# A change to a kernel

A Trainium2 kernel in Tile for eight cores. Each change is traced through the code before it is run; then its result is given, and at the end why.

## The inputs

From the reference program:

~~~python
D_MODEL = 2048
BATCH = 1
SEQ = 512
DEPTH = 1
PLE_DIM = 256
SG_HEADS = 4
SG_HEAD_DIM = 128
SG_WIDTH = SG_HEADS * SG_HEAD_DIM
SG_CHUNK = 128
SC_GROUPS = 4
SC_GROUP_DIM = 128
SC_WIDTH = SC_GROUPS * SC_GROUP_DIM
SC_KERNEL = 3
GDN_HEADS = 8
GDN_HEAD_DIM = 128
GDN_WIDTH = GDN_HEADS * GDN_HEAD_DIM
GDN_CONV = 4
GDN_CHUNK = 64
MIX_WIDTH = SG_WIDTH + SC_WIDTH + GDN_WIDTH
D_FF = 4 * D_MODEL
EPS = 1e-6
IN_SIZES = (2 * SG_WIDTH, 3 * SC_WIDTH, 3 * GDN_WIDTH, GDN_WIDTH, GDN_HEADS, GDN_HEADS)
IN_COLS = int(sum(IN_SIZES))
IN_SPLITS = [int(s) for s in np.cumsum(IN_SIZES)[:-1]]
kernel_name = "hybrid_sgu_shortconv_gdn_block"
_first_inputs = setup_float32
_narrow_inputs = setup_float32
~~~

The reference program's inputs, by name, type and shape, before any split over the cores:

~~~text
x: bfloat16 [1, 512, 2048]
p: bfloat16 [1, 1, 512, 256]
norm_mix: bfloat16 [1, 2048]
w_in: bfloat16 [1, 2048, 6672]
sg_ln_g: bfloat16 [1, 512]
sg_ln_b: bfloat16 [1, 512]
sg_w: bfloat16 [1, 4, 128, 128]
sg_b: bfloat16 [1, 4, 128]
sc_conv: bfloat16 [1, 3, 512]
gdn_conv: bfloat16 [1, 4, 3072]
gdn_a_log: bfloat16 [1, 8]
gdn_dt_bias: bfloat16 [1, 8]
gdn_norm: bfloat16 [1, 128]
out_norm_a: bfloat16 [1, 512]
out_norm_b: bfloat16 [1, 512]
w_o: bfloat16 [1, 2048, 2048]
norm_ffn: bfloat16 [1, 2048]
w_ff1: bfloat16 [1, 2048, 8192]
w_ff2: bfloat16 [1, 8192, 2048]
norm_ple: bfloat16 [1, 2048]
w_ple_gate: bfloat16 [1, 2048, 2048]
w_ple_proj: bfloat16 [1, 256, 2048]
norm_final: bfloat16 [2048]
~~~

## The kernel

This version passes the check below. Parts that the changes do not touch are left out, as marked.

~~~python
import math
from collections import deque
import numpy as np
import ml_dtypes
from concourse import mybir, bass
BF = mybir.dt.bfloat16
F32 = mybir.dt.float32
OP = mybir.AluOpType
AF = mybir.ActivationFunctionType
G8 = [list(range(8))]
ALL = ("core_a", "core_b", "hbm")
PAIR = ("core_a", "core_b")
EPS = 1e-6
def input_shard_spec():
    return {
        "sg_ln_g": (None, PAIR),
        "sg_ln_b": (None, PAIR),
        "sg_w": (None, PAIR, None, None),
        "sg_b": (None, PAIR, None),
        "sc_conv": (None, None, PAIR),
        "gdn_a_log": (None, ALL),
        "gdn_dt_bias": (None, ALL),
# ... lines 23 to 29 left out
R_SC, R_GN, R_OA, R_OB, R_SB, R_NF, R_PLE, R_B = 0, 3, 4, 5, 6, 7, 9, 25
def constants():
    i = np.arange(128)
    I, J = i[:, None], i[None, :]
    c = {}
    c["ident"] = (I == J).astype(np.float32)
    c["ident2"] = c["ident"]
    for s in range(7):
        c["m%d" % s] = ((I >> (s + 1) == J >> (s + 1)) & ((I >> s) & 1 == 1) & ((J >> s) & 1 == 0)).astype(np.float32)
    c["tril"] = (J <= I).astype(np.float32)
    c["triu"] = (I <= J).astype(np.float32)
    c["pair"] = (I % 32 == J % 32).astype(np.float32)
    c["up"] = np.where(J > I, 1e30, 0).astype(np.float32)
    names = list(c)
    return names, np.stack([c[n] for n in names], 1).astype(ml_dtypes.bfloat16)
def kernel(tc, ins, outs):
    nc = tc.nc
    out = outs[0]
    PE, DV, AC, PO, SP = nc.tensor, nc.vector, nc.scalar, nc.gpsimd, nc.sync
    pid = SP.partition_id()
    pidv = DV.partition_id()
    pidp = PO.partition_id()
    pida = AC.partition_id()
    with tc.sbuf_pool(name="big", bufs=1) as big, tc.sbuf_pool(name="sb", bufs=1) as sb, tc.psum_pool(name="ps", bufs=1) as pp:
        BANKS = {"A": (0, 2), "B": (2, 4), "C": (6, 2)}
        def bank(name, tag, dt=F32):
            first, n = BANKS[tag]
            return pp.tile([128, 512 if dt == F32 else 1024], dt, name=name, tag=tag, bufs=n, offset=first * 2048)
        def one_bank(name, i):
            return pp.tile([128, 512], F32, name=name, offset=i * 2048)
        def st(shape, dt, name, **kw):
            return sb.tile(shape, dt, name=name, **kw)
        def at(off, shape, name, dt=BF, **kw):
            return big.tile(shape, dt, name=name, offset=off, **kw)
        def after(waiter, earlier):
            tc.add_manual_dep(waiter.ins, earlier.ins.name, mybir.DependencyInfo(mybir.DependencyClass.Sync, mybir.DependencyReason.DATA), reason="paced load")
        onesb = st([128, 128], BF, "onesb")
        DV.memset(onesb[:], 1.0)
        onec = st([128, 1], F32, "onec")
# ... lines 69 to 78 left out
        def keep_busy(n):
            for _ in range(n):
                PE.matmul(dumb[:], lhsT=dum[:, 0:128], rhs=dum[:], start=True, stop=True)
        with tc.manual_schedule(engines={mybir.EngineType.PE, mybir.EngineType.Activation, mybir.EngineType.DVE, mybir.EngineType.Pool}):
            keep_busy(10)
            cn, cb = constants()
            cbd = nc.inline_tensor(cb, "cbd")
# ... lines 86 to 94 left out
            C = {n: cbt[:, j - 2, :] for j, n in enumerate(cn) if j >= 2}
# ... lines 96 to 98 left out
            def wload(off, col, n, name, dyn):
                t = at(off, [128, 16, n], name)
                SP.dma_start(out=t[:], in_=wbig[:, :, bass.ds(col + dyn * n, n)])
                return t
            w_ab = st([128, 16, 16], BF, "w_ab")
            SP.dma_start(out=w_ab[:], in_=wbig[:, :, 6656:6672])
            wk = at(32896, [128, 16, 128], "wk")
            for hf in range(2):
                SP.dma_start(out=wk[:, hf * 8:hf * 8 + 8, :], in_=wbig[:, hf * 8:hf * 8 + 8, bass.ds(3584 + pid * 128, 128)])
            SP.dma_start(out=cbt[:], in_=cbd[:, 2:, :])
            SP.dma_start(out=prmG[:], in_=ins["gdn_conv"][0].rearrange("j (s h c) -> j s h c", s=3, h=8)[:, :, bass.ds(pid, 1), :].rearrange("j s o c -> j s (o c)"))
            wv = wload(32896 + 8192, 4608, 128, "wv", pid)
            wq = wload(32896 + 4096, 2560, 128, "wq", pid)
            hp = pid // 2
            wz = wload(32896 + 12288, 5632, 128, "wz", pid)
            wsg = at(49280, [128, 16, 2, 128], "wsg")
            for j in range(2):
                SP.dma_start(out=wsg[:, :, j, :], in_=wbig[:, :, bass.ds(512 * j + hp * 128, 128)])
            wsc = at(65792, [128, 16, 3, 128], "wsc")
            for j in (1, 2, 0):
# ... lines 119 to 124 left out
            def load_ff1(i):
                return SP.dma_start(out=wf1[i][:], in_=ins["w_ff1"][0].rearrange("(k p) c -> p k c", p=128)[:, :, i * 256:(i + 1) * 256])
# ... lines 127 to 150 left out
            def rsq(o, i):
                PO.tensor_tensor(out=o, in0=i, in1=mhalf[:, 0:o.shape[-1]], op=OP.pow)
            def param_cols(prm, n, name, tag="A"):
                b = bank(name + "b", tag, BF)
                PE.transpose(b[:, 0:n], prm[:], ident[0:n, 0:n])
                t = st([128, n], F32, name)
                DV.tensor_copy(out=t[:], in_=b[:, 0:n])
                return t
# ... lines 159 to 163 left out
            for i in range(4):
# ... lines 165 to 172 left out
                for j in (0, 1, 3, 2):
                    for t in range(4):
                        PE.matmul(ssb[:, t:t + 1], lhsT=sqx[:, 4 * i + j, t * 128:(t + 1) * 128], rhs=onesb[:, 0:1], start=False, stop=(i == 3 and j == 2 and t == 3))
                keep_busy(4 if i < 3 else 1)
            ab = bank("ab", "C")
            def ab_mm(i):
                for k in range(16):
                    PE.matmul(ab[:, i * 16:i * 16 + 16], lhsT=xnT[:, k, 2 + i * 128:2 + i * 128 + 128], rhs=w_ab[:, k, :], start=(k == 0), stop=(k == 15))
            for i in range(4):
                ab_mm(i)
            sst = st([128, 4], F32, "sst")
            DV.tensor_scalar(out=sst[:], in0=ssb[:, 0:4], scalar1=1.0 / 2048, scalar2=EPS, op0=OP.mult, op1=OP.add)
            rx = st([128, 4], F32, "rx")
            rsq(rx[:], sst[:])
            sgw_raw = st([128, 128], BF, "sgw_raw")
            PO.dma_start(out=sgw_raw[:], in_=ins["sg_w"][0, 0])
# ... lines 189 to 196 left out
            th_ = (pidp % 2) * 256
            def xh_copy(q):
                AC.copy(out=xh[:, q * 4:q * 4 + 4, :], in_=xnT[:, q * 4:q * 4 + 4, bass.ds(tha, 258)])
            xh_copy(0)
            xh_copy(1)
            def rows_diag(r, n):
                dd = at(147712, [128, 4, 128], "rsd", tag="rsd", bufs=2)
                for c in range(n):
                    DV.tensor_scalar(out=dd[:, c, :], in0=ident, scalar1=r[:, c:c + 1], scalar2=None, op0=OP.mult)
                return dd
            def rows_mm(dd, n, name, tag):
                w = bank(name + "rw", tag)
                for c in range(n):
                    PE.matmul(w[:, c * 128:(c + 1) * 128], lhsT=onesb[:], rhs=dd[:, c, :], start=True, stop=True)
                return w
            def sum_cols(sq, n, name, tag):
                b = bank(name + "ss", tag)
                for c in range(n):
                    PE.matmul(b[:, c:c + 1], lhsT=sq[:, c * 128:(c + 1) * 128], rhs=onesb[:, 0:1], start=True, stop=True)
                return b[:, 0:n]
            dgc = st([128, 15, 128], BF, "dgc")
            rdx = rows_diag(rx, 4)
            abv = ab[:, 0:64].rearrange("p (i c) -> p i c", c=16)
            av = st([128, 4], F32, "av")
            bv = st([128, 4], F32, "bv")
            DV.tensor_tensor(out=av[:].unsqueeze(2), in0=abv[:, :, bass.ds(pidv, 1)], in1=rx[:].unsqueeze(2), op=OP.mult)
            DV.tensor_scalar(out=av[:], in0=av[:], scalar1=dtb[:, 0:1], scalar2=None, op0=OP.add)
            na = st([128, 4], F32, "na")
            DV.scalar_tensor_tensor(out=na[:], in0=av[:], scalar=-1.0, in1=av[:], op0=OP.mult, op1=OP.min)
            DV.tensor_tensor(out=bv[:].unsqueeze(2), in0=abv[:, :, bass.ds(pidv + 8, 1)], in1=rx[:].unsqueeze(2), op=OP.mult)
            ea = st([128, 4], F32, "ea")
            AC.activation(out=ea[:], in_=na[:], func=AF.Exp)
            la = st([128, 4], F32, "la")
            AC.activation(out=la[:], in_=ea[:], func=AF.Ln, bias=onec[:])
            spv = st([128, 4], F32, "spv")
            DV.scalar_tensor_tensor(out=spv[:], in0=av[:], scalar=0.0, in1=la[:], op0=OP.max, op1=OP.add)
            gv = st([128, 4], F32, "gv")
            DV.tensor_scalar(out=gv[:], in0=spv[:], scalar1=eal[:], scalar2=-1.0, op0=OP.mult, op1=OP.mult)
            todo = deque()
            owed = [0.0]
            def fill(us):
                owed[0] += us
                while todo and owed[0] > 0:
                    cost, f = todo.popleft()
                    owed[0] -= cost
                    f()
                if not todo:
                    owed[0] = 0.0
            def need(key):
                while key not in V:
                    fill(0.01 - owed[0])
            def later(cost, f):
                todo.append((cost, f))
            V = {}
            def mm_job(name, n_mm, cost, mm, tag="A"):
                def step(i):
                    def f():
                        if i == 0:
                            V[name] = bank(name, tag)
                        mm(V[name], i)
                    return f
                return [(cost, step(i)) for i in range(n_mm)]
            def proj_job(w, name):
                return mm_job(name, 16, 0.263, lambda b, k: PE.matmul(b[:], lhsT=w[:, k, :], rhs=xnT[:, k, 2:514], start=(k == 0), stop=(k == 15)))
            def silu2(y, name):
                th = at(143616, [128, 512], "th", tag="th", bufs=2)
                AC.activation(out=th[:], in_=y, func=AF.Tanh, scale=0.5)
                o = st([128, 512], BF, name)
                DV.scalar_tensor_tensor(out=o[:], in0=th[:], scalar=1.0, in1=y, op0=OP.add, op1=OP.mult)
                return o
            def pre_(name):
                pre = st([128, 515], BF, "pre", tag="pre", bufs=2)
                DV.memset(pre[:, 0:3], 0.0)
                DV.tensor_tensor(out=pre[:, 3:515], in0=V[name + "p"][:], in1=rrow[:, 2:514], op=OP.mult)
                V[name + "pre"] = pre
            def cv_(s, name):
                pre = V[name + "pre"]
                cv = bank(name + "cv", "A")
                for j in range(4):
                    PE.matmul(cv[:], lhsT=dgc[:, 4 * s + j, :], rhs=pre[:, j:j + 512], start=(j == 0), stop=(j == 3))
                V[name + "2"] = silu2(cv[:], name + "2")
            def sq_(name):
                sq = at(145664, [128, 512], "sq", tag="sq", bufs=2)
                AC.activation(out=sq[:], in_=V[name + "2"][:], func=AF.Square)
                V[name + "sq"] = sq
            def tok(src, name, tag):
                b = bank(name, tag, BF)
                for c in range(4):
                    PE.transpose(b[:, c * 128:(c + 1) * 128], src[:, c * 128:(c + 1) * 128], ident)
                return b[:, 0:512].rearrange("p (c d) -> p c d", c=4)
            def bc(col):
                return col.unsqueeze(2).broadcast_to([128, 4, 128])
            CH = [slice(c * 128, (c + 1) * 128) for c in range(4)]
# ... lines 290 to 299 left out
            def vt_():
                vt = tok(V["v2"], "vt", "C")
                DV.tensor_tensor(out=vk[:, :, 0:128], in0=vt, in1=bc(V["hbr"][:]), op=OP.mult)
                V["vt"] = vt
            def q_ss():
                b = sum_cols(V["qsq"][:], 4, "q", "C")
                bq = st([128, 4], F32, "bq")
                DV.tensor_scalar(out=bq[:], in0=b, scalar1=4 * EPS, scalar2=128 * EPS, op0=OP.add, op1=OP.mult)
                V["bq"] = bq
            def own():
                rh = st([128, 258], BF, "rh")
                PO.tensor_copy(out=rh[:], in_=rrow[:, bass.ds(th_, 258)])
                rh2 = st([128, 258], BF, "rh2")
                PO.tensor_tensor(out=rh2[:], in0=rh[:], in1=rh[:], op=OP.mult)
                rxh = st([128, 2], F32, "rxh")
                PO.tensor_copy(out=rxh[:], in_=rx[:, bass.ds((pidp % 2) * 2, 2)])
                V.update(rh=rh, rh2=rh2, rxh=rxh)
            def uv_mm(b, i):
                n, k = i // 16, i % 16
                PE.matmul(b[:, n * 256:(n + 1) * 256], lhsT=xh[:, k, 2 + n * 128:2 + n * 128 + 128], rhs=wsg[:, k, :, :].rearrange("p a b -> p (a b)"), start=(k == 0), stop=(k == 15))
            def qk_():
                qn = V["q2"]
                qe = at(134400, [128, 512], "qe")
# ... lines 323 to 335 left out
            ujob = mm_job("uv", 32, 0.132, uv_mm)
            def params_b():
                V["pcB"] = param_cols(prmB, R_B, "pcB", "C")
                for j in range(3):
                    PO.tensor_scalar(out=dgc[:, 12 + j, :], in0=ident, scalar1=V["pcB"][:, R_SC + j:R_SC + j + 1], scalar2=None, op0=OP.mult)
                sgm = st([128, 128], BF, "sgm")
                PO.tensor_tensor(out=sgm[:], in0=sgw_raw[:], in1=C["tril"], op=OP.mult)
                V["sgm"] = sgm
            def z_():
                zs = st([128, 512], BF, "zs")
                DV.tensor_tensor(out=zs[:], in0=V["zb"][:], in1=rrow[:, 2:514], op=OP.mult)
                z2 = silu2(zs[:], "z2")
                zg = at(137472, [128, 512], "zg")
                DV.tensor_scalar(out=zg[:], in0=z2[:], scalar1=V["pcB"][:, R_GN:R_GN + 1], scalar2=0.5, op0=OP.mult, op1=OP.mult)
                V["zg"] = zg
            def sgw_t():
                b = bank("sgwT", "C", BF)
                PE.transpose(b[:, 0:128], V["sgm"][:], ident)
                sgwT = st([128, 128], BF, "sgwT")
                AC.copy(out=sgwT[:], in_=b[:, 0:128])
                V["sgwT"] = sgwT
# ... lines 357 to 367 left out
            ysc = st([128, 256], BF, "ysc")
            def g_a():
                uv = V["uv"]
                for n in range(2):
# ... lines 372 to 384 left out
            def g_c():
                for n in range(2):
                    DV.tensor_scalar(out=vh[:, n, :], in0=g2[:, n, 1, :], scalar1=mv[:, n, 0:1], scalar2=rl[:, n:n + 1], op0=OP.subtract, op1=OP.mult)
                for j, op in ((0, OP.mult), (1, OP.add)):
                    DV.tensor_tensor(out=vh[:], in0=vh[:], in1=lnb[:, j, :].unsqueeze(1).broadcast_to([128, 2, 128]), op=op)
            def g_d():
                fb = bank("fb", "C")
                for n in range(2):
                    PE.matmul(fb[:, n * 128:(n + 1) * 128], lhsT=V["sgwT"][:], rhs=vh[:, n, :], start=True, stop=True)
                ssa = st([128, 2], F32, "ssa")
                for n in range(2):
                    DV.scalar_tensor_tensor(out=ya[:, n, :], in0=fb[:, n * 128:(n + 1) * 128], scalar=V["pcB"][:, R_SB:R_SB + 1], in1=g2[:, n, 0, :], op0=OP.add, op1=OP.mult)
                    AC.activation(out=st([128, 512], BF, "jk", tag="jk")[:, 0:128], in_=ya[:, n, :], func=AF.Square, accum_out=ssa[:, n:n + 1])
                V["ssa"] = ssa
            def g_e():
                DV.tensor_scalar(out=ra[:], in0=V["ssa"][:], scalar1=1.0 / 128, scalar2=4 * EPS, op0=OP.mult, op1=OP.add)
                rsq(ra[:], ra[:])
            def g_f():
                for n in range(2):
                    DV.tensor_scalar(out=da[:, n, :], in0=ident, scalar1=ra[:, n:n + 1], scalar2=None, op0=OP.mult)
                b = bank("yaT", "C")
                for n in range(2):
                    PE.matmul(b[:, n * 128:(n + 1) * 128], lhsT=ya[:, n, :], rhs=da[:, n, :], start=True, stop=True)
                AC.activation(out=ysg[:], in_=b[:, 0:256], func=AF.Copy, scale=V["pcB"][:, R_OA:R_OA + 1])
                send(2, ysg)
            def sc_mm(j):
                lo, n = (2, 256) if j == 0 else (0, 258)
                return mm_job("scp%d" % j, 16, 0.134, lambda b, k: PE.matmul(b[:, 0:n], lhsT=wsc[:, k, j, :], rhs=xh[:, k, lo:258], start=(k == 0), stop=(k == 15)))
            def sc1_():
                gcs_ = st([128, 258], BF, "gcs")
                DV.tensor_tensor(out=gcs_[:], in0=V["scp1"][:, 0:258], in1=V["rh2"][:], op=OP.mult)
                V["gcs"] = gcs_
            def sc2_():
                gm = st([128, 258], BF, "gm")
                DV.tensor_tensor(out=gm[:], in0=V["scp2"][:, 0:258], in1=V["gcs"][:], op=OP.mult)
                V["gm"] = gm
            def sc0_():
                gbs = st([128, 256], BF, "gbs")
                DV.tensor_tensor(out=gbs[:], in0=V["scp0"][:, 0:256], in1=V["rh"][:, 2:258], op=OP.mult)
                V["gbs"] = gbs
# ... lines 425 to 434 left out
            s1, s2, s0 = sc_mm(1), sc_mm(2), sc_mm(0)
            def run(job, *marks):
                at_ = 0
                for n, cost, f in marks:
                    todo.extend(job[at_:n])
                    later(cost, f)
                    at_ = n
                todo.extend(job[at_:])
            run(zjob, (4, 0, lambda: pre_("q")), (12, 1.05, lambda: cv_(0, "q")))
            run(ujob, (2, 0.1, params_b), (4, 0, lambda: sq_("q")), (8, 0.1, q_ss), (10, 0.4, qk_), (16, 0, z_), (24, 0.1, sgw_t))
            run(s1, (3, 0, g_a))
            run(s2, (1, 0, sc1_), (5, 0, g_b))
            run(s0, (2, 0, sc2_), (9, 0, g_c))
            later(0.4, sccv_)
            def y_ss():
                b = sum_cols(V["ybq"][:], 2, "y", "C")
                v = st([128, 2], F32, "yv")
                DV.tensor_scalar(out=v[:], in0=b, scalar1=1.0 / 128, scalar2=EPS, op0=OP.mult, op1=OP.add)
                rsq(v[:], v[:])
                V["ydd"] = rows_diag(v, 2)
            def y_out():
                w = rows_mm(V["ydd"], 2, "y", "C")
                DV.scalar_tensor_tensor(out=ysc[:], in0=V["yb"][:], scalar=V["pcB"][:, R_OB:R_OB + 1], in1=w[:, 0:256], op0=OP.mult, op1=OP.mult)
                send(3, ysc)
            kjob = proj_job(wk, "kp")
            for _, f in kjob[0:8]:
                f()
            xr = rows_mm(rdx, 4, "x", "C")
            AC.copy(out=rrow[:, 2:514], in_=xr[:])
            bt = st([128, 4], F32, "bt")
            AC.activation(out=bt[:], in_=bv[:], func=AF.Tanh, scale=0.5)
            xh_copy(2)
            xh_copy(3)
            b = bank("prmGb", "B", BF)
            for s_ in range(3):
                PE.transpose(b[:, s_ * 4:s_ * 4 + 4], prmG[:, s_, :], ident[0:4, 0:4])
            pcG = st([128, 12], F32, "pcG")
            DV.tensor_copy(out=pcG[:], in_=b[:, 0:12])
            for j in (4, 5, 6, 7):
                DV.tensor_scalar(out=dgc[:, j, :], in0=ident, scalar1=pcG[:, j:j + 1], scalar2=None, op0=OP.mult)
            triu = at(158976, [128, 128], "triu", F32)
            DV.tensor_copy(out=triu[:], in_=C["triu"])
            for j in (8, 9, 10, 11, 0, 1, 2, 3):
                PO.tensor_scalar(out=dgc[:, j, :], in0=ident, scalar1=pcG[:, j:j + 1], scalar2=None, op0=OP.mult)
            for _, f in kjob[8:16]:
                f()
            gsm = bank("gsm", "C")
            PE.matmul(gsm[:, 0:4], lhsT=triu[:], rhs=gv[:], start=True, stop=True)
            PE.matmul(gsm[:, 4:8], lhsT=ones32[:], rhs=gv[:], start=True, stop=True)
            grow = bank("grow", "C")
            for c in range(4):
                PE.matmul(grow[:, CH[c]], lhsT=gv[:, c:c + 1].broadcast_to([128, 128]), rhs=triu[:], start=True, stop=True)
            pre_("k")
            gcol = st([128, 8], F32, "gcol")
            DV.tensor_copy(out=gcol[:], in_=gsm[:, 0:8])
            d1 = at(151808, [128, 4, 128], "d1", F32)
            dec1 = at(130304, [128, 4, 128], "dec1")
            for c in range(4):
                DV.scalar_tensor_tensor(out=d1[:, c, :], in0=grow[:, CH[c]], scalar=gcol[:, c:c + 1], in1=C["up"], op0=OP.subtract, op1=OP.add)
            own()
            cv_(1, "k")
            AC.activation(out=dec1[:], in_=d1[:], func=AF.Exp, scale=-1.0)
            sq_("k")
            k2_ = V["k2"]
            beta = st([128, 4], F32, "beta")
            DV.tensor_scalar(out=beta[:], in0=bt[:], scalar1=0.5, scalar2=0.5, op0=OP.mult, op1=OP.add)
# ... lines 501 to 514 left out
            UT = [None, None]
            def mask(e, s):
                e.tensor_tensor(out=nM[s][:], in0=negA[:], in1=C["m%d" % s].unsqueeze(1).broadcast_to([128, 4, 128]), op=OP.mult)
# ... lines 518 to 536 left out
            def scal_a():
                DV.tensor_tensor(out=gd[:], in0=gcol[:, 4:8], in1=gcol[:, 0:4], op=OP.subtract)
                AC.activation(out=egc[:, 0:8], in_=gcol[:], func=AF.Exp)
                AC.activation(out=egc[:, 8:12], in_=gd[:], func=AF.Exp)
                AC.activation(out=erow[:], in_=grow[:], func=AF.Exp)
            def scal_b():
                DV.tensor_tensor(out=bex[:], in0=beta[:], in1=egc[:, 0:4], op=OP.mult)
                DV.tensor_tensor(out=bex[:], in0=bex[:], in1=kr2[:], op=OP.mult)
                DV.scalar_tensor_tensor(out=hbr[:], in0=beta[:], scalar=0.5, in1=kr[:], op0=OP.mult, op1=OP.mult)
                V["hbr"] = hbr
            def kt_():
                kt = at(146688, [128, 4, 128], "kts")
                AC.copy(out=kt[:], in_=tok(k2_, "kt", "C"))
                V["kt"] = kt
            def kbe_():
                PO.tensor_tensor(out=vk[:, :, 128:256], in0=V["kt"][:], in1=bc(bex[:]), op=OP.mult)
            def ktail_():
                PO.tensor_tensor(out=ktail[:], in0=V["kt"][:], in1=bc(egc[:, 8:12]), op=OP.mult)
            extra = deque([scal_a, scal_b, kt_, kbe_, ktail_])
            Ws = [None, None]
            def half(name, i):
                return pp.tile([128, 512], F32, name=name, tag="inv%d" % i, bufs=1, offset=(2 + i) * 2048)
            def w_part(s, g):
                w = half("w%d%d" % (s, g), g)
                for c in range(2):
                    PE.matmul(w[:, CH[c]], lhsT=nM[s][:, 2 * g + c, :], rhs=ident if s == 0 else UT[g][:, 0, CH[c]], start=True, stop=True)
                if s:
                    Ws[g] = st([128, 256], BF, "W", tag="W%d" % g, bufs=2)
                DV.tensor_tensor(out=Ws[g][:] if s else UT[g][:, 0, :], in0=w[:, 0:256], in1=ident2, op=OP.add)
# ... lines 566 to 580 left out
            def send(j, src):
                xc.remote_dma_broadcast_einops(yA[j][:], src[:], remote_sem=xc.sems[j], repeat="R p f -> S p R f")
                xc.wait_inc(xc.sems[j], 16, acquire=[yA[j][:]])
# ... lines 584 to 597 left out
            U = [UT[c // 2][:, 0, (c % 2) * 128:(c % 2) * 128 + 128] for c in range(4)]
# ... lines 599 to 612 left out
            S = [None] * 4
# ... lines 614 to 617 left out
            def s_first(c):
                sb_[c] = bank("sb%d" % c, "B")
                PE.matmul(sb_[c][:, 0:128], lhsT=ktail[:, c, :], rhs=sol[:, c, 0:128], start=True, stop=(c == 0))
# ... lines 621 to 629 left out
            def v_part(c):
                vb = bank("vn%d" % c, "B")
                PE.matmul(vb[:, 0:128], lhsT=nkcdT[:, CH[c]], rhs=S[c][:], start=True, stop=True)
                DV.tensor_tensor(out=vnew[:, c, :], in0=vb[:, 0:128], in1=sol[:, c, 0:128], op=OP.add)
            def mn_part(c):
                b = bank("mn%d" % c, "B")
                PE.matmul(b[:, 0:128], lhsT=sol[:, c, 128:256], rhs=ktail[:, c, :], start=True, stop=True)
                AC.activation(out=mn[:, CH[c]], in_=b[:, 0:128], func=AF.Copy, scale=-1.0)
            def s_next(c):
                S[c + 1] = st([128, 128], BF, "S%d" % c)
                if c:
                    PE.matmul(sb_[c][:, 0:128], lhsT=mn[:, CH[c]], rhs=S[c][:], start=False, stop=True)
                    DV.scalar_tensor_tensor(out=S[c + 1][:], in0=S[c][:], scalar=egc[:, 4 + c:5 + c], in1=sb_[c][:, 0:128], op0=OP.mult, op1=OP.add)
                else:
                    DV.tensor_copy(out=S[1][:], in_=sb_[0][:, 0:128])
            yc = [None, None]
            def o_norm_a(h):
                osq = st([128, 256], BF, "osq", tag="osq", bufs=2)
                AC.activation(out=osq[:], in_=ob[h][:, 0:256], func=AF.Square)
                V["osq%d" % h] = osq
                og = at(138496 + 512 * h, [128, 256], "og%d" % h)
                DV.tensor_tensor(out=og[:], in0=ob[h][:, 0:256], in1=V["zg"][:, h * 256:h * 256 + 256], op=OP.mult)
                V["og%d" % h] = og
            def o_norm_b(h):
                b = sum_cols(V["osq%d" % h][:], 2, "o%d" % h, "B")
                v = st([128, 2], F32, "ov", tag="ov", bufs=2)
                DV.scalar_tensor_tensor(out=v[:], in0=b, scalar=1.0 / 128, in1=V["bq"][:, 2 * h:2 * h + 2], op0=OP.mult, op1=OP.add)
                rsq(v[:], v[:])
                V["odd%d" % h] = rows_diag(v, 2)
            def o_norm_c(h):
                w = rows_mm(V["odd%d" % h], 2, "o%d" % h, "B")
                yc[h] = st([128, 256], BF, "yc%d" % h)
                DV.tensor_tensor(out=yc[h][:], in0=w[:, 0:256], in1=V["og%d" % h][:], op=OP.mult)
            F = 0.8
# ... lines 664 to 703 left out
            CT = [slice(0, 128), slice(128, 256)]
            def wo_part(j, ct, last):
                if j < 2:
                    for k in range(8):
                        PE.matmul(h2[ct][:, j * 256:j * 256 + 256], lhsT=wo[:, 8 + k, CT[ct]], rhs=yA[j][:, k, :], start=False, stop=(last and k == 7))
                else:
                    for k in range(4):
                        PE.matmul(h2[ct][:], lhsT=wo[:, 4 * (j - 2) + k, CT[ct]], rhs=yA[j][:, 2 * k:2 * k + 2, :], start=False, stop=(last and k == 3))
            def wo_both(j):
                for ct in range(2):
                    wo_part(j, ct, False)
            for ct in range(2):
                PE.matmul(h2[ct][:], lhsT=rrow[:, 0:1].broadcast_to([128, 128]), rhs=wo[:, 0:2, :], start=True, stop=False)
                for i in range(4):
                    PE.matmul(h2[ct][:, CH[i]], lhsT=xown[:, i, CT[ct]], rhs=ident, start=False, stop=False)
            g_d()
            y_ss()
            g_e()
            wo_both(0)
            y_out()
            g_f()
            ex.__exit__(None, None, None)
            wo_both(1)
            wo_both(3)
            hA = [at(119040 + 8192 * c, [128, 8, 512], "hA%d" % c) for c in range(2)]
            hT = st([128, 16, 64], BF, "hT")
            with tc.collective(replica_groups=G8, shared_outs=[hA[0][:], hA[1][:], hT[:]], sems=3) as cc:
                for ct in range(2):
                    wo_part(2, ct, True)
                    AC.activation(out=hg[:, ct, :], in_=h2[ct][:], func=AF.Copy, scale=pcB[:, R_NF + ct:R_NF + ct + 1])
                    cc.remote_dma_broadcast_einops(hA[ct][:], hg[:, ct, :], remote_sem=cc.sems[ct], repeat="R p f -> S p R f")
                    DV.tensor_copy(out=hr[:, :, ct, :].rearrange("p s (h t) -> p h s t", h=2), in_=h2[ct][:].rearrange("p (h s t) -> p h s t", h=2, s=8))
                cc.remote_dma_broadcast_einops(hT[:].rearrange("p (r a) f -> p r a f", a=2), hr[:], remote_sem=cc.sems[2], rearrange="R p S a f -> S p R a f")
                for ct in range(2):
                    cc.wait_inc(cc.sems[ct], 16, acquire=[hA[ct][:]])
                cc.wait_inc(cc.sems[2], 16, acquire=[hT[:]])
            hid = at(135424, [128, 8, 512], "hid")
            def ff1_part(b, m, ct):
                first = None
                for r in range(8):
                    i_ = PE.matmul(b[:], lhsT=wf1[m // 2][:, 2 * r + ct, (m % 2) * 128:(m % 2) * 128 + 128], rhs=hA[ct][:, r, :], start=(ct == 0 and r == 0), stop=(ct == 1 and r == 7))
                    first = first or i_
                return first
            def ff1_end(b, m):
                r = st([128, 512], BF, "rl1", tag="rl1", bufs=2)
                AC.activation(out=r[:], in_=b[:], func=AF.Relu)
                DV.tensor_tensor(out=hid[:, m, :], in0=r[:], in1=r[:], op=OP.mult)
# ... lines 751 to 753 left out
            def load_gate(k):
                after(SP.dma_start(out=wg[k][:], in_=ins["w_ple_gate"][0, k * 128:(k + 1) * 128, :]), firsts[0])
            dumb2 = one_bank("dumb2", 6)
            for _ in range(6):
                PE.matmul(dumb2[:], lhsT=wo[:, 0, 0:128], rhs=wo[:, 0:2, :], start=True, stop=True)
            fb1 = [one_bank("f1_%d" % m, m + 2) for m in range(4)]
            firsts = [ff1_part(fb1[m], m, 0) for m in range(4)]
# ... lines 761 to 774 left out
            def f1_full(m):
                b = one_bank("f1_%d" % m, m - 4)
                ff1_part(b, m, 0)
                ff1_part(b, m, 1)
                ff1_end(b, m)
# ... lines 780 to 792 left out
            b = pp.tile([128, 1024], BF, name="ptp", offset=6 * 2048)
# ... lines 794 to 811 left out
            PIECES = [[(0, 8), (8, 8)], [(0, 6), (6, 6), (12, 2), (14, 2)]]
# ... lines 813 to 822 left out
            PO.tensor_copy(out=pair[:], in_=C["pair"])
            ss3 = [None, None]
            hs = [None, None]
            def ff2_tile(h, j):
                q = [i for i, (lo, n) in enumerate(PIECES[h]) if lo <= j < lo + n][0]
                lo, n = PIECES[h][q]
                b = pp.tile([128, 512], F32, name="f2", tag="f2", bufs=2, offset=0)
                for k in range(8):
                    PE.matmul(b[:, 0:256], lhsT=wf2[k][:, j * 128:(j + 1) * 128], rhs=hid[:, k, h * 256:h * 256 + 256], start=(k == 0), stop=(k == 7))
                AC.copy(out=snd[h][q][:, :, j - lo, :], in_=b[:, 0:256].rearrange("p (s t) -> p s t", s=8))
                if j == lo + n - 1:
                    sem = cc.sems[2 * h + q]
                    cc.remote_dma_broadcast_einops(rcv[h][q][:], snd[h][q][:], remote_sem=sem, rearrange="R p S a f -> S p R a f")
                    cc.wait_inc(sem, 16, acquire=[rcv[h][q][:]])
            def sum_piece(h, q):
                lo, n = PIECES[h][q]
                w = n * 32
                src = rcv[h][q][:].rearrange("p r a f -> p r (a f)")
                rb = r2[:, h * 32:h * 32 + 32].unsqueeze(1).broadcast_to([128, n, 32])
                ks, fs = slice(lo, lo + n), slice(h * 32, h * 32 + 32)
                last = h == 1 and q >= 2
                t = at(71936, [128, 8, 32], "h3t", F32, tag="h3t")
                if last:
                    b = pp.tile([128, 512], F32, name="f2s", tag="f2", bufs=2, offset=0)
                    for r in range(8):
                        PE.matmul(b[:, 0:w], lhsT=ident, rhs=src[:, r, :], start=(r == 0), stop=(r == 7))
                    sm = b[:, 0:w].rearrange("p (a f) -> p a f", a=n)
                else:
                    t1 = at(65792, [128, 4, 256], "t1", F32, tag="t1")
                    DV.tensor_tensor(out=t1[:, :, 0:w], in0=src[:, 0:4, :], in1=src[:, 4:8, :], op=OP.add)
                    t2 = at(69888, [128, 2, 256], "t2", F32, tag="t2")
                    DV.tensor_tensor(out=t2[:, :, 0:w], in0=t1[:, 0:2, 0:w], in1=t1[:, 2:4, 0:w], op=OP.add)
                    DV.tensor_tensor(out=t[:, 0:n, :].rearrange("p a f -> p (a f)"), in0=t2[:, 0, 0:w], in1=t2[:, 1, 0:w], op=OP.add)
                    sm = t[:, 0:n, :]
                DV.tensor_tensor(out=t[:, 0:n, :], in0=sm, in1=rb, op=OP.mult)
                DV.tensor_tensor(out=h3[:, ks, fs], in0=t[:, 0:n, :], in1=hT[:, ks, fs], op=OP.add)
                DV.tensor_tensor(out=h3g[:, ks, fs], in0=h3[:, ks, fs], in1=pcB[:, R_PLE + lo:R_PLE + lo + n].unsqueeze(2).broadcast_to([128, n, 32]), op=OP.mult)
                if q == 0:
                    hs[h] = at(72960, [128, 16, 32], "hs", tag="hs")
                    ss3[h] = one_bank("ss3_%d" % h, 2)
                (DV if last else PO).tensor_tensor(out=hs[h][:, ks, :], in0=h3[:, ks, fs], in1=h3[:, ks, fs], op=OP.mult)
            def gate_piece(h, q):
                lo, n = PIECES[h][q]
                fs = slice(h * 32, h * 32 + 32)
                for k in range(lo, lo + n):
                    for qq in range(4):
                        PE.matmul(gt[h][qq * 32:qq * 32 + 32, :], lhsT=h3g[:, k, fs], rhs=wg[k][:, qq * 512:(qq + 1) * 512], start=(k == 0), stop=(k == 15), tile_position=(0, qq * 32))
                for k in range(lo, lo + n):
                    for qq in range(4):
                        PE.matmul(ss3[h][qq * 32:qq * 32 + 32, 0:1], lhsT=hs[h][:, k, :], rhs=onesb[:, 0:1], start=(k == 0), stop=(k == 15), tile_position=(0, qq * 32))
                for k in range(lo, lo + n):
                    qq = k // 4
                    PE.matmul(ht[h][qq * 32:qq * 32 + 32, (k % 4) * 128:(k % 4) * 128 + 128], lhsT=h3[:, k, fs], rhs=ident, start=True, stop=True, tile_position=(0, qq * 32))
            E_ = {}
            def ep_a(h):
                v = st([128, 1], F32, "r3h%d" % h)
                DV.tensor_scalar(out=v[:], in0=ss3[h][:, 0:1], scalar1=4.0 / 2048, scalar2=4 * EPS, op0=OP.mult, op1=OP.add)
                rsq(v[:], v[:])
                E_["r3h"] = v
            def ep_b(h):
                tg = st([128, 512], BF, "tg", tag="tg", bufs=2)
                AC.activation(out=tg[:], in_=gt[h][:], func=AF.Tanh, scale=E_["r3h"][:])
                DV.scalar_tensor_tensor(out=tg[:], in0=tg[:], scalar=1.0, in1=pj[:, h, :], op0=OP.add, op1=OP.mult)
                DV.tensor_tensor(out=h4[h][:], in0=ht[h][:], in1=tg[:], op=OP.add)
            def ep_c(h):
                s4 = st([128, 1], F32, "s4_%d" % h)
                AC.activation(out=st([128, 512], BF, "jk", tag="jk")[:], in_=h4[h][:], func=AF.Square, accum_out=s4[:])
                E_["s4"] = s4
            def ep_d(h):
                b = one_bank("n4_%d" % h, 3)
                PE.matmul(b[:, 0:1], lhsT=pair[:], rhs=E_["s4"][:], start=True, stop=True)
                v = st([128, 1], F32, "r4_%d" % h)
                DV.tensor_scalar(out=v[:], in0=b[:, 0:1], scalar1=1.0 / 2048, scalar2=EPS, op0=OP.mult, op1=OP.add)
                rsq(v[:], v[:])
                E_["r4"] = v
            def ep_e(h):
                DV.scalar_tensor_tensor(out=fo[:, h, :], in0=h4[h][:], scalar=E_["r4"][:], in1=nfb[:], op0=OP.mult, op1=OP.mult)
                sem = cc.sems[6 if h == 0 else 0]
                cc.remote_dma_broadcast_einops(fA[h][:], fo[:, h, :], remote_sem=sem, repeat="R p f -> S p R f")
                cc.wait_inc(sem, 16, acquire=[fA[h][:]])
            def ep_f(h):
                ov = out[0, h * 256:(h + 1) * 256, :].rearrange("(r t) (q c) -> q t r c", r=8, q=4)
                for q in range(4):
                    (SP if q % 2 == 0 or h == 0 else AC).dma_start(out=ov[q], in_=fA[h][q * 32:q * 32 + 32, :, :])
            with tc.collective(replica_groups=G8, shared_outs=[r[:] for rr in rcv for r in rr] + [fA[0][:]], sems=7) as cc:
# ... lines 908 to 932 left out
                ff2_tile(1, 14)
                sum_piece(1, 1)
                ff2_tile(1, 15)
                sum_piece(1, 2)
                gate_piece(1, 1)
                sum_piece(1, 3)
                gate_piece(1, 2)
# ... lines 940 to 945 left out
                ep_c(1)
                ep_d(1)
                ep_e(1)
            ep_f(1)
~~~

## The check

Each version is built for the chip and then run in the instruction-level simulator with its race detector on. The run must end, and the outputs must be finite and agree with the reference within bounds. A version can fail by a data race, a semaphore race, a deadlock, NaN or inf, wrong values, a read of memory that it has not written, or a refusal by the build. The simulator fills memory that was never written with NaN and refuses most reads of bytes that still belong to an earlier tile. Tile gives a tile its slot at its first write; tiles of one tag take their slots in the order in which the code first writes them, while other ready work may be reordered; a deadlock over slots is found when the kernel is built.

## Change 1, to the kernel above

~~~diff
--- before.py
+++ after.py
@@ -34,12 +34,12 @@
     c = {}
     c["ident"] = (I == J).astype(np.float32)
     c["ident2"] = c["ident"]
+    c["triu"] = (I <= J).astype(np.float32)
+    c["up"] = np.where(J > I, 1e30, 0).astype(np.float32)
     for s in range(7):
         c["m%d" % s] = ((I >> (s + 1) == J >> (s + 1)) & ((I >> s) & 1 == 1) & ((J >> s) & 1 == 0)).astype(np.float32)
     c["tril"] = (J <= I).astype(np.float32)
-    c["triu"] = (I <= J).astype(np.float32)
     c["pair"] = (I % 32 == J % 32).astype(np.float32)
-    c["up"] = np.where(J > I, 1e30, 0).astype(np.float32)
     names = list(c)
     return names, np.stack([c[n] for n in names], 1).astype(ml_dtypes.bfloat16)
 def kernel(tc, ins, outs):
@@ -101,13 +101,14 @@
                 SP.dma_start(out=t[:], in_=wbig[:, :, bass.ds(col + dyn * n, n)])
                 return t
             w_ab = st([128, 16, 16], BF, "w_ab")
-            SP.dma_start(out=w_ab[:], in_=wbig[:, :, 6656:6672])
             wk = at(32896, [128, 16, 128], "wk")
             for hf in range(2):
                 SP.dma_start(out=wk[:, hf * 8:hf * 8 + 8, :], in_=wbig[:, hf * 8:hf * 8 + 8, bass.ds(3584 + pid * 128, 128)])
-            SP.dma_start(out=cbt[:], in_=cbd[:, 2:, :])
+            SP.dma_start(out=w_ab[:], in_=wbig[:, :, 6656:6672])
             SP.dma_start(out=prmG[:], in_=ins["gdn_conv"][0].rearrange("j (s h c) -> j s h c", s=3, h=8)[:, :, bass.ds(pid, 1), :].rearrange("j s o c -> j s (o c)"))
+            SP.dma_start(out=cbt[:, 0:2, :], in_=cbd[:, 2:4, :])
             wv = wload(32896 + 8192, 4608, 128, "wv", pid)
+            SP.dma_start(out=cbt[:, 2:, :], in_=cbd[:, 4:, :])
             wq = wload(32896 + 4096, 2560, 128, "wq", pid)
             hp = pid // 2
             wz = wload(32896 + 12288, 5632, 128, "wz", pid)
@@ -175,11 +176,10 @@
                         PE.matmul(ssb[:, t:t + 1], lhsT=sqx[:, 4 * i + j, t * 128:(t + 1) * 128], rhs=onesb[:, 0:1], start=False, stop=(i == 3 and j == 2 and t == 3))
                 keep_busy(4 if i < 3 else 1)
             ab = bank("ab", "C")
+            dgc = st([128, 15, 128], BF, "dgc")
             def ab_mm(i):
                 for k in range(16):
                     PE.matmul(ab[:, i * 16:i * 16 + 16], lhsT=xnT[:, k, 2 + i * 128:2 + i * 128 + 128], rhs=w_ab[:, k, :], start=(k == 0), stop=(k == 15))
-            for i in range(4):
-                ab_mm(i)
             sst = st([128, 4], F32, "sst")
             DV.tensor_scalar(out=sst[:], in0=ssb[:, 0:4], scalar1=1.0 / 2048, scalar2=EPS, op0=OP.mult, op1=OP.add)
             rx = st([128, 4], F32, "rx")
@@ -216,22 +216,6 @@
                 return b[:, 0:n]
             dgc = st([128, 15, 128], BF, "dgc")
             rdx = rows_diag(rx, 4)
-            abv = ab[:, 0:64].rearrange("p (i c) -> p i c", c=16)
-            av = st([128, 4], F32, "av")
-            bv = st([128, 4], F32, "bv")
-            DV.tensor_tensor(out=av[:].unsqueeze(2), in0=abv[:, :, bass.ds(pidv, 1)], in1=rx[:].unsqueeze(2), op=OP.mult)
-            DV.tensor_scalar(out=av[:], in0=av[:], scalar1=dtb[:, 0:1], scalar2=None, op0=OP.add)
-            na = st([128, 4], F32, "na")
-            DV.scalar_tensor_tensor(out=na[:], in0=av[:], scalar=-1.0, in1=av[:], op0=OP.mult, op1=OP.min)
-            DV.tensor_tensor(out=bv[:].unsqueeze(2), in0=abv[:, :, bass.ds(pidv + 8, 1)], in1=rx[:].unsqueeze(2), op=OP.mult)
-            ea = st([128, 4], F32, "ea")
-            AC.activation(out=ea[:], in_=na[:], func=AF.Exp)
-            la = st([128, 4], F32, "la")
-            AC.activation(out=la[:], in_=ea[:], func=AF.Ln, bias=onec[:])
-            spv = st([128, 4], F32, "spv")
-            DV.scalar_tensor_tensor(out=spv[:], in0=av[:], scalar=0.0, in1=la[:], op0=OP.max, op1=OP.add)
-            gv = st([128, 4], F32, "gv")
-            DV.tensor_scalar(out=gv[:], in0=spv[:], scalar1=eal[:], scalar2=-1.0, op0=OP.mult, op1=OP.mult)
             todo = deque()
             owed = [0.0]
             def fill(us):
@@ -440,9 +424,10 @@
                     later(cost, f)
                     at_ = n
                 todo.extend(job[at_:])
-            run(zjob, (4, 0, lambda: pre_("q")), (12, 1.05, lambda: cv_(0, "q")))
-            run(ujob, (2, 0.1, params_b), (4, 0, lambda: sq_("q")), (8, 0.1, q_ss), (10, 0.4, qk_), (16, 0, z_), (24, 0.1, sgw_t))
-            run(s1, (3, 0, g_a))
+            run(zjob[0:12], (2, 0, lambda: pre_("q")), (7, 1.05, lambda: cv_(0, "q")))
+            run(ujob, (4, 0.1, params_b), (8, 0, lambda: sq_("q")), (14, 0.1, q_ss), (18, 0.4, qk_), (26, 0.1, sgw_t))
+            run(zjob[12:16], (1, 0, g_a))
+            run(s1, (2, 0, z_))
             run(s2, (1, 0, sc1_), (5, 0, g_b))
             run(s0, (2, 0, sc2_), (9, 0, g_c))
             later(0.4, sccv_)
@@ -457,14 +442,10 @@
                 DV.scalar_tensor_tensor(out=ysc[:], in0=V["yb"][:], scalar=V["pcB"][:, R_OB:R_OB + 1], in1=w[:, 0:256], op0=OP.mult, op1=OP.mult)
                 send(3, ysc)
             kjob = proj_job(wk, "kp")
-            for _, f in kjob[0:8]:
+            for _, f in kjob:
                 f()
             xr = rows_mm(rdx, 4, "x", "C")
             AC.copy(out=rrow[:, 2:514], in_=xr[:])
-            bt = st([128, 4], F32, "bt")
-            AC.activation(out=bt[:], in_=bv[:], func=AF.Tanh, scale=0.5)
-            xh_copy(2)
-            xh_copy(3)
             b = bank("prmGb", "B", BF)
             for s_ in range(3):
                 PE.transpose(b[:, s_ * 4:s_ * 4 + 4], prmG[:, s_, :], ident[0:4, 0:4])
@@ -472,19 +453,42 @@
             DV.tensor_copy(out=pcG[:], in_=b[:, 0:12])
             for j in (4, 5, 6, 7):
                 DV.tensor_scalar(out=dgc[:, j, :], in0=ident, scalar1=pcG[:, j:j + 1], scalar2=None, op0=OP.mult)
+            for i in range(4):
+                ab_mm(i)
+            pre_("k")
+            for j in (8, 9, 10, 11, 0, 1, 2, 3):
+                PO.tensor_scalar(out=dgc[:, j, :], in0=ident, scalar1=pcG[:, j:j + 1], scalar2=None, op0=OP.mult)
+            abv = ab[:, 0:64].rearrange("p (i c) -> p i c", c=16)
+            av = st([128, 4], F32, "av")
+            bv = st([128, 4], F32, "bv")
+            DV.tensor_tensor(out=av[:].unsqueeze(2), in0=abv[:, :, bass.ds(pidv, 1)], in1=rx[:].unsqueeze(2), op=OP.mult)
+            DV.tensor_scalar(out=av[:], in0=av[:], scalar1=dtb[:, 0:1], scalar2=None, op0=OP.add)
+            na = st([128, 4], F32, "na")
+            DV.scalar_tensor_tensor(out=na[:], in0=av[:], scalar=-1.0, in1=av[:], op0=OP.mult, op1=OP.min)
+            DV.tensor_tensor(out=bv[:].unsqueeze(2), in0=abv[:, :, bass.ds(pidv + 8, 1)], in1=rx[:].unsqueeze(2), op=OP.mult)
+            ea = st([128, 4], F32, "ea")
+            AC.activation(out=ea[:], in_=na[:], func=AF.Exp)
+            la = st([128, 4], F32, "la")
+            AC.activation(out=la[:], in_=ea[:], func=AF.Ln, bias=onec[:])
+            spv = st([128, 4], F32, "spv")
+            DV.scalar_tensor_tensor(out=spv[:], in0=av[:], scalar=0.0, in1=la[:], op0=OP.max, op1=OP.add)
+            gv = st([128, 4], F32, "gv")
+            DV.tensor_scalar(out=gv[:], in0=spv[:], scalar1=eal[:], scalar2=-1.0, op0=OP.mult, op1=OP.mult)
+            bt = st([128, 4], F32, "bt")
+            AC.activation(out=bt[:], in_=bv[:], func=AF.Tanh, scale=0.5)
+            xh_copy(2)
+            xh_copy(3)
             triu = at(158976, [128, 128], "triu", F32)
             DV.tensor_copy(out=triu[:], in_=C["triu"])
-            for j in (8, 9, 10, 11, 0, 1, 2, 3):
-                PO.tensor_scalar(out=dgc[:, j, :], in0=ident, scalar1=pcG[:, j:j + 1], scalar2=None, op0=OP.mult)
-            for _, f in kjob[8:16]:
-                f()
+            cvk = bank("kcv", "A")
+            for j in range(4):
+                PE.matmul(cvk[:], lhsT=dgc[:, 4 + j, :], rhs=V["kpre"][:, j:j + 512], start=(j == 0), stop=(j == 3))
             gsm = bank("gsm", "C")
             PE.matmul(gsm[:, 0:4], lhsT=triu[:], rhs=gv[:], start=True, stop=True)
             PE.matmul(gsm[:, 4:8], lhsT=ones32[:], rhs=gv[:], start=True, stop=True)
             grow = bank("grow", "C")
             for c in range(4):
                 PE.matmul(grow[:, CH[c]], lhsT=gv[:, c:c + 1].broadcast_to([128, 128]), rhs=triu[:], start=True, stop=True)
-            pre_("k")
             gcol = st([128, 8], F32, "gcol")
             DV.tensor_copy(out=gcol[:], in_=gsm[:, 0:8])
             d1 = at(151808, [128, 4, 128], "d1", F32)
@@ -492,7 +496,7 @@
             for c in range(4):
                 DV.scalar_tensor_tensor(out=d1[:, c, :], in0=grow[:, CH[c]], scalar=gcol[:, c:c + 1], in1=C["up"], op0=OP.subtract, op1=OP.add)
             own()
-            cv_(1, "k")
+            V["k2"] = silu2(cvk[:], "k2")
             AC.activation(out=dec1[:], in_=d1[:], func=AF.Exp, scale=-1.0)
             sq_("k")
             k2_ = V["k2"]
@@ -709,26 +713,29 @@
                 else:
                     for k in range(4):
                         PE.matmul(h2[ct][:], lhsT=wo[:, 4 * (j - 2) + k, CT[ct]], rhs=yA[j][:, 2 * k:2 * k + 2, :], start=False, stop=(last and k == 3))
-            def wo_both(j):
-                for ct in range(2):
-                    wo_part(j, ct, False)
-            for ct in range(2):
+            def resid(ct):
                 PE.matmul(h2[ct][:], lhsT=rrow[:, 0:1].broadcast_to([128, 128]), rhs=wo[:, 0:2, :], start=True, stop=False)
                 for i in range(4):
                     PE.matmul(h2[ct][:, CH[i]], lhsT=xown[:, i, CT[ct]], rhs=ident, start=False, stop=False)
             g_d()
+            resid(0)
+            wo_part(0, 0, False)
             y_ss()
             g_e()
-            wo_both(0)
+            wo_part(1, 0, False)
+            resid(1)
             y_out()
             g_f()
             ex.__exit__(None, None, None)
-            wo_both(1)
-            wo_both(3)
+            wo_part(0, 1, False)
+            wo_part(3, 0, False)
             hA = [at(119040 + 8192 * c, [128, 8, 512], "hA%d" % c) for c in range(2)]
             hT = st([128, 16, 64], BF, "hT")
             with tc.collective(replica_groups=G8, shared_outs=[hA[0][:], hA[1][:], hT[:]], sems=3) as cc:
                 for ct in range(2):
+                    if ct:
+                        wo_part(1, 1, False)
+                        wo_part(3, 1, False)
                     wo_part(2, ct, True)
                     AC.activation(out=hg[:, ct, :], in_=h2[ct][:], func=AF.Copy, scale=pcB[:, R_NF + ct:R_NF + ct + 1])
                     cc.remote_dma_broadcast_einops(hA[ct][:], hg[:, ct, :], remote_sem=cc.sems[ct], repeat="R p f -> S p R f")
@@ -754,7 +761,7 @@
             def load_gate(k):
                 after(SP.dma_start(out=wg[k][:], in_=ins["w_ple_gate"][0, k * 128:(k + 1) * 128, :]), firsts[0])
             dumb2 = one_bank("dumb2", 6)
-            for _ in range(6):
+            for _ in range(11):
                 PE.matmul(dumb2[:], lhsT=wo[:, 0, 0:128], rhs=wo[:, 0:2, :], start=True, stop=True)
             fb1 = [one_bank("f1_%d" % m, m + 2) for m in range(4)]
             firsts = [ff1_part(fb1[m], m, 0) for m in range(4)]
@@ -856,47 +863,54 @@
                     sm = t[:, 0:n, :]
                 DV.tensor_tensor(out=t[:, 0:n, :], in0=sm, in1=rb, op=OP.mult)
                 DV.tensor_tensor(out=h3[:, ks, fs], in0=t[:, 0:n, :], in1=hT[:, ks, fs], op=OP.add)
-                DV.tensor_tensor(out=h3g[:, ks, fs], in0=h3[:, ks, fs], in1=pcB[:, R_PLE + lo:R_PLE + lo + n].unsqueeze(2).broadcast_to([128, n, 32]), op=OP.mult)
                 if q == 0:
                     hs[h] = at(72960, [128, 16, 32], "hs", tag="hs")
                     ss3[h] = one_bank("ss3_%d" % h, 2)
                 (DV if last else PO).tensor_tensor(out=hs[h][:, ks, :], in0=h3[:, ks, fs], in1=h3[:, ks, fs], op=OP.mult)
+                DV.tensor_tensor(out=h3g[:, ks, fs], in0=h3[:, ks, fs], in1=pcB[:, R_PLE + lo:R_PLE + lo + n].unsqueeze(2).broadcast_to([128, n, 32]), op=OP.mult)
             def gate_piece(h, q):
                 lo, n = PIECES[h][q]
                 fs = slice(h * 32, h * 32 + 32)
                 for k in range(lo, lo + n):
-                    for qq in range(4):
-                        PE.matmul(gt[h][qq * 32:qq * 32 + 32, :], lhsT=h3g[:, k, fs], rhs=wg[k][:, qq * 512:(qq + 1) * 512], start=(k == 0), stop=(k == 15), tile_position=(0, qq * 32))
+                    qq = k // 4
+                    PE.matmul(ht[h][qq * 32:qq * 32 + 32, (k % 4) * 128:(k % 4) * 128 + 128], lhsT=h3[:, k, fs], rhs=ident, start=True, stop=True, tile_position=(0, qq * 32))
                 for k in range(lo, lo + n):
                     for qq in range(4):
                         PE.matmul(ss3[h][qq * 32:qq * 32 + 32, 0:1], lhsT=hs[h][:, k, :], rhs=onesb[:, 0:1], start=(k == 0), stop=(k == 15), tile_position=(0, qq * 32))
                 for k in range(lo, lo + n):
-                    qq = k // 4
-                    PE.matmul(ht[h][qq * 32:qq * 32 + 32, (k % 4) * 128:(k % 4) * 128 + 128], lhsT=h3[:, k, fs], rhs=ident, start=True, stop=True, tile_position=(0, qq * 32))
+                    for qq in range(4):
+                        PE.matmul(gt[h][qq * 32:qq * 32 + 32, :], lhsT=h3g[:, k, fs], rhs=wg[k][:, qq * 512:(qq + 1) * 512], start=(k == 0), stop=(k == 15), tile_position=(0, qq * 32))
             E_ = {}
             def ep_a(h):
                 v = st([128, 1], F32, "r3h%d" % h)
                 DV.tensor_scalar(out=v[:], in0=ss3[h][:, 0:1], scalar1=4.0 / 2048, scalar2=4 * EPS, op0=OP.mult, op1=OP.add)
                 rsq(v[:], v[:])
                 E_["r3h"] = v
+            HC = [slice(0, 256), slice(256, 512)]
             def ep_b(h):
+                DV.tensor_tensor(out=h4[h][:], in0=ht[h][:], in1=pj[:, h, :], op=OP.add)
+                s4 = st([128, 2], F32, "s4_%d" % h)
                 tg = st([128, 512], BF, "tg", tag="tg", bufs=2)
-                AC.activation(out=tg[:], in_=gt[h][:], func=AF.Tanh, scale=E_["r3h"][:])
-                DV.scalar_tensor_tensor(out=tg[:], in0=tg[:], scalar=1.0, in1=pj[:, h, :], op0=OP.add, op1=OP.mult)
-                DV.tensor_tensor(out=h4[h][:], in0=ht[h][:], in1=tg[:], op=OP.add)
+                for c in HC:
+                    AC.activation(out=tg[:, c], in_=gt[h][:, c], func=AF.Tanh, scale=E_["r3h"][:])
+                for i, c in enumerate(HC):
+                    DV.tensor_tensor(out=tg[:, c], in0=tg[:, c], in1=pj[:, h, c], op=OP.mult)
+                    DV.tensor_tensor(out=h4[h][:, c], in0=h4[h][:, c], in1=tg[:, c], op=OP.add)
+                E_["s4"] = s4
             def ep_c(h):
-                s4 = st([128, 1], F32, "s4_%d" % h)
-                AC.activation(out=st([128, 512], BF, "jk", tag="jk")[:], in_=h4[h][:], func=AF.Square, accum_out=s4[:])
-                E_["s4"] = s4
+                for i, c in enumerate(HC):
+                    AC.activation(out=st([128, 512], BF, "jk", tag="jk")[:, c], in_=h4[h][:, c], func=AF.Square, accum_out=E_["s4"][:, i:i + 1])
             def ep_d(h):
                 b = one_bank("n4_%d" % h, 3)
-                PE.matmul(b[:, 0:1], lhsT=pair[:], rhs=E_["s4"][:], start=True, stop=True)
+                for i in range(2):
+                    PE.matmul(b[:, 0:1], lhsT=pair[:], rhs=E_["s4"][:, i:i + 1], start=(i == 0), stop=(i == 1))
                 v = st([128, 1], F32, "r4_%d" % h)
                 DV.tensor_scalar(out=v[:], in0=b[:, 0:1], scalar1=1.0 / 2048, scalar2=EPS, op0=OP.mult, op1=OP.add)
                 rsq(v[:], v[:])
                 E_["r4"] = v
             def ep_e(h):
                 DV.scalar_tensor_tensor(out=fo[:, h, :], in0=h4[h][:], scalar=E_["r4"][:], in1=nfb[:], op0=OP.mult, op1=OP.mult)
+            def ep_s(h):
                 sem = cc.sems[6 if h == 0 else 0]
                 cc.remote_dma_broadcast_einops(fA[h][:], fo[:, h, :], remote_sem=sem, repeat="R p f -> S p R f")
                 cc.wait_inc(sem, 16, acquire=[fA[h][:]])
@@ -933,6 +947,7 @@
                 ff2_tile(1, 14)
                 sum_piece(1, 1)
                 ff2_tile(1, 15)
+                ep_s(0)
                 sum_piece(1, 2)
                 gate_piece(1, 1)
                 sum_piece(1, 3)
@@ -946,4 +961,5 @@
                 ep_c(1)
                 ep_d(1)
                 ep_e(1)
+                ep_s(1)
             ep_f(1)
~~~

### Trace

1. The hunks in order.
 - `constants`: `triu` and `up` become entries 2 and 3.
 - Loads: `w_ab` goes after `wk`, and the `cbt` load is split in two.
 - A second `dgc = st(...)` appears, and the `ab_mm` loop leaves its early place.
 - The gate block `abv`…`gv` moves down, after `pre_("k")`.
 - `run` schedule: `zjob` is cut at 12, `g_a` is marked in its tail, and `z_` moves into `s1`.
 - `kjob` runs whole; `bt`, `xh_copy(2)`, `xh_copy(3)` and `triu` move later; the k convolution is written inline into `cvk` (tag A).
 - `wo_both` is split into `wo_part` calls, some after `ex.__exit__`; the loop over `ct` before `g_d()` becomes `resid`.
 - `dumb2` goes from 6 to 11 matmuls.
 - `sum_piece` writes `hs` before `h3g`; `gate_piece` goes ht, ss3, gt.
 - `ep_b`, `ep_c`, `ep_d` work in halves, and `s4` is [128, 2].
 - `ep_e` loses its send to `ep_s`, called after `ff2_tile(1, 15)` and after `ep_e(1)`.

2. Do the constant indices still agree? The names are ident, ident2, triu, up, m0..m6, tril, pair: 13. `C` maps entry j to `cbt[:, j - 2, :]`, so triu is 0, up 1, m0 2, tril 9, pair 10. The loads are `cbt[:, 0:2, :]` from `cbd[:, 2:4, :]` and `cbt[:, 2:, :]` from `cbd[:, 4:, :]`, which is 9 onto 9. Every slice is written, and by name it is the right one.

3. Does the double `dgc` split writer from reader? Nothing writes the first tile between its creation and the retained `dgc = st([128, 15, 128], BF, "dgc")`. The closures `cv_` and `params_b` read the name when called, after the second binding. A tile gets its slot at its first write, so the first takes none. All `dgc` writes and reads use the second tile. How the builder treats an abandoned tile of the same name is not printed; nothing printed makes it read or wait.

4. Tag C has banks 6 and 7. `ab` is created early, but its first write now follows `xr`. The order is xr, ab, gsm, grow. `gsm` needs xr's bank, freed by `AC.copy(out=rrow[:, 2:514], in_=xr[:])`. `grow` needs ab's, freed by the DV reads into `av` and `bv`. Neither reader needs gsm or grow, so no cycle forms.
 The bank also holds four groups: `ab_mm(0)` uses columns 0:16, `ab_mm(1)` 16:32, `ab_mm(2)` 32:48, `ab_mm(3)` 48:64. Each finishes before the next `start`. The Trainium skill's PSUM page says `first_mm` clears bits, not data, so earlier columns survive.

5. Operands of the moved gate block. `rx` is written by `rsq` before `rdx`; `abv` is defined before `av`. AC runs the rrow copy, ea, la, bt, xh_copy. DV runs the pcG copy, dgc 4..7, `pre_("k")`, then av. `pre_` needs `V["kp"]`, present since all 16 steps ran, and rrow.
 PE runs kp, xr, prmGb, ab, then cvk, which needs `V["kpre"]` and dgc 4..7, both earlier on DV. gsm needs `gv` and `triu`, also ahead of it. All the edges point backward in program order.

6. Tag A has banks 0 and 1. kp is freed by `pre_("k")`; `cvk` is freed by `V["k2"] = silu2(cvk[:], "k2")`, with no A allocation between. The indices `dgc[:, 4 + j, :]` with j = 0..3 equal `4 * s + j` for s = 1.

7. Does cutting `zjob` starve tag A? zb starts with qp in the other bank, and `pre_("q")` after step 1 frees qp. `cv_` after step 6 takes that bank and silu2 frees it. uv takes it at ujob step 0 while zb stays open with 12 of 16 matmuls. These groups lie in different banks, so uv's start does not clear zb's bits.
 Step 12 of zjob follows, then g_a reads uv, then steps 13..15 finish zb, then scp1 opens. It can take uv's bank once its readers finish, or zb's once `z_` reads it. `z_` is traced after s1's first two matmuls, but its data need only zb, rrow and pcB, and nothing printed before it on DV needs scp1.
 g_a and g_b are partly left out, so whether g_b also reads uv is not visible; even then z_ frees zb's bank before `sc1_`. scp2 and scp0 follow the releases by z_ and sc1_.

8. Keys of `V`: `params_b` precedes `q_ss`, `qk_` and `sgw_t`; `z_` uses `V["pcB"]`, set during ujob. By cost `z_` comes at about 10.4 µs of queued work against about 8.0 before. Its consumer is `V["zg"]` in `o_norm_a`, whose calls are partly left out. The call order cannot be checked; this stays a small open risk of a missing key.

9. Does each `h2` column tile still get all its terms once? ct 0: resid, 0, 1, 3, then 2 with `last`. ct 1: resid, 0, then in the loop 1, 3, and 2 with `last`. Only resid's first matmul has `start=True`, and it covers all 512 columns. Both sums are complete.

10. `wo_part(1, 0, False)` now reads `yA[1]` before `ex.__exit__`. `send` ends in `xc.wait_inc(xc.sems[j], 16, acquire=[yA[j][:]])`, which orders the read. The call of `send(1, …)` is left out. The matmul may hold PE while it waits for other cores, delaying sends 3 and 2; if send 1 is issued before this point on every core, as its place after `o_norm_c` suggests, no core waits on a later send.
 `wo_part(1, 1)` and `(3, 1)` run after hA[0]'s broadcast. hA covers 119040 to 135424; the place of yA is left out, so an overlap cannot be excluded.

11. Epilogue arithmetic: before, `(tanh + 1) * pj + ht`; now `ht + pj`, then `+ tanh * pj`. Equal but for rounding. The halves 0:256 and 256:512 cover all 512 columns. `s4` columns 0 and 1 are both written by `accum_out`, and `ep_d` adds them with start at i = 0 and stop at i = 1. Matching shapes and no unwritten column.

12. `gate_piece`: does running ht first disturb gt or ss3? ht's starts touch its own tile; ss3 has k = 0 and k = 15 as its ends, as has gt. For the last pieces (12..13, 14..15), qq = 3 and columns 0:256 then 256:512 of ht are written. h3 and hs precede their reads, and h3g still precedes gt's.

13. `ep_s(0)` must follow `ep_e(0)`, whose call is left out. The previous send sat in `ep_e(0)`, and the shared `E_` entries suggest it ran before half 1's tail; the printed lines do not show it. Semaphore 6 remains separate. Half 1 uses `sems[0]` again in the same order as before, and `ep_s(1)` directly follows `ep_e(1)`, so its wait keeps its place.

14. No printed step gives a fault. The riskiest new access is the early read of `yA[1]`, closed by `xc.wait_inc(xc.sems[j], 16, acquire=[yA[j][:]])`. The open places include the left-out calls of `ep_e(0)`, `send(1, …)` and `need`, and the address of yA. The forecast is a pass.

Verdict before the run: it passes the check (chance of passing: 75 in 100).

### Result

The version passed the check.

## Why change 1 passed

A near version deadlocked:

~~~text
concourse.bass_interp.DeadlockException: Deadlock detected!
Tile qcv_862 (needed by I-863, InstMatmult from kernel.py::260) is waiting for a slot of tag 'A' of pool 'ps' (bufs=2); all of that tag's slots are held by uv_857, zb_785.
If the tiles on a line above must be live at the same time, raise bufs= for their tag or give some of them another tag.
If tiles on the same bytes must be live at the same time, give one of them other bytes, for example with offset= or a larger ring window.
Core 0, ins I-864, InstMatmult from kernel.py::260 deadlocked waiting for instruction I-863, InstMatmult from kernel.py::260 to start in instruction I-864
[cut]
~~~

From that version to this one:

~~~diff
--- before.py
+++ after.py
@@ -425,7 +425,7 @@
                     at_ = n
                 todo.extend(job[at_:])
-            run(zjob[0:8], (4, 0, lambda: pre_("q")))
-            run(ujob, (4, 1.05, lambda: cv_(0, "q")), (8, 0.1, params_b), (12, 0, lambda: sq_("q")), (16, 0.1, q_ss), (20, 0.4, qk_), (26, 0.1, sgw_t))
-            run(zjob[8:16], (1, 0, g_a))
+            run(zjob[0:12], (2, 0, lambda: pre_("q")), (7, 1.05, lambda: cv_(0, "q")))
+            run(ujob, (4, 0.1, params_b), (8, 0, lambda: sq_("q")), (14, 0.1, q_ss), (18, 0.4, qk_), (26, 0.1, sgw_t))
+            run(zjob[12:16], (1, 0, g_a))
             run(s1, (2, 0, z_))
             run(s2, (1, 0, sc1_), (5, 0, g_b))
~~~

The place most likely to break was tag `A`, declared as `"A": (0, 2)`: two PSUM banks for `qp`, `zb`, `qcv`, `uv` and the `scp` tiles. The change splits `zjob`, so `zb` stays open while `uv` is being filled, and any third `A` tile in that stretch has no bank.

`run(zjob[0:12], (2, 0, lambda: pre_("q")), (7, 1.05, lambda: cv_(0, "q")))` keeps it right. After two `zb` matmuls `pre_("q")` reads `qp`; after seven, `cv_` puts `qcv` in the other bank, and `silu2` reads it out. Only afterwards does `ujob` open `uv`, with `zb` at 12 of 16.

The near version called `cv_` at mark 4 of `ujob`, after `zjob[0:8]`. `zb` then had 8 of 16 matmuls and `uv` 4 of 32. The message says exactly this: `qcv_862` waits for a slot of tag 'A', held by `uv_857, zb_785`. The remaining matmuls of both holders were queued behind `cv_`'s matmuls under `tc.manual_schedule`, so neither tile could be finished, read and released. The rule comes from the code (`bufs=n`, the queue order) and the message. The kernel before the change ran `cv_` inside the whole `zjob`, before `uv` opened.

The trace in hindsight. The forecast was right. Step 7 decided it: it ran the two banks of tag `A` through `qp`, `zb`, `qcv` and `uv` and found `cv_` placed before `uv` opens. Step 14 ranked the read of `yA[1]` as riskiest; the near run shows the bank order was the one that broke.

The pass settles for the checker the open doubts of steps 3 (abandoned `dgc`), 8 (`V["zg"]` present when used), 10 (place of `yA`, send order) and 13 (call of `ep_e(0)`). Steps 8, 10 and 13, and `g_b` in step 7, rested on left-out lines; step 3 rested on how the builder treats a tile that is never written. Step 8's sums recount to about 10.45 and 7.97. Behaviour on a chip was not run.

To carry over. When a change splits an accumulation job and queues other jobs inside the gap, list the open tiles of that PSUM tag at each queued step, and check that no new tile of the tag is first written while open tiles hold all its `bufs` and need later matmuls on the same queue.
